# A change to a kernel

A Trainium2 kernel in Tile. Each change is traced through the code before it is run; then its result is given, and at the end why.

## The inputs

From the reference program:

~~~python
D_MODEL = 1024
BATCH = 1
SEQ = 256
DEPTH = 2
DEC_BATCH = 1
DEC_SEQ = 512
PAST_LEN = 128
EPS = 1e-6
NEG_INF = -1e30
Q_BLOCK = 128
CONV_CH = 256
CONV_WIDTH = 31
SGU_CH = 256
SGU_GROUPS = 4
SGU_CHUNK = 128
MLA_HEADS = 4
MLA_Q_RANK = 256
MLA_KV_RANK = 128
MLA_NOPE = 64
MLA_ROPE = 32
MLA_V = 64
MLA_THETA = 10000.0
DIL_GROUPS = ((128, 1), (512, 4), (2048, 16))
N_DIL = 3
DIL_HEADS = 4
DIL_HEAD_DIM = 64
ROPE_THETA = 500000.0
ROPE_DIMS = DIL_HEAD_DIM // 4
N_BRANCH = 4
D_FF = 2816
FFN_CONV_WIDTH = 3
N_A = 2 * CONV_CH
N_B = 2 * SGU_CH
N_C = MLA_Q_RANK + MLA_KV_RANK + MLA_ROPE
N_D = 3 * N_DIL * DIL_HEADS * DIL_HEAD_DIM
N_G = N_BRANCH * D_MODEL
N_IN = N_A + N_B + N_C + N_D + N_G
IN_SPLITS = (N_A, N_A + N_B, N_A + N_B + N_C, N_A + N_B + N_C + N_D)
kernel_name = 'hybrid_gated_encoder'
~~~

The reference program's inputs, by name, type and shape:

~~~text
x_prompt: float32 [1, 256, 1024]
x_sample: float32 [1, 512, 1024]
attn_norm: float32 [2, 1024]
w_in: float32 [2, 1024, 7840]
conv_w: float32 [2, 31, 256]
conv_b: float32 [2, 256]
conv_ln_g: float32 [2, 256]
conv_ln_b: float32 [2, 256]
conv_w_o: float32 [2, 256, 1024]
sgu_ln_g: float32 [2, 256]
sgu_ln_b: float32 [2, 256]
sgu_w_s: float32 [2, 4, 128, 128]
sgu_b_s: float32 [2, 4, 128]
sgu_w_o: float32 [2, 256, 1024]
mla_g_cq: float32 [2, 256]
mla_g_ckv: float32 [2, 128]
mla_w_uq: float32 [2, 256, 384]
mla_w_ukv: float32 [2, 128, 512]
mla_g_qn: float32 [2, 96]
mla_g_kn: float32 [2, 96]
mla_w_o: float32 [2, 256, 1024]
dil_g_qn: float32 [2, 64]
dil_g_kn: float32 [2, 64]
dil_w_o: float32 [2, 256, 1024]
w_out: float32 [2, 1024, 1024]
ffn_norm: float32 [2, 1024]
ffn_w_up: float32 [2, 1024, 5632]
ffn_conv_w: float32 [2, 3, 5632]
ffn_conv_b: float32 [2, 5632]
ffn_w_down: float32 [2, 2816, 1024]
~~~

## The kernel

This version passes the check below. Parts that the changes do not touch are left out, as marked.

~~~python
import math
from contextlib import ExitStack
import numpy as np
import concourse.bass as bass
import concourse.tile as tile
from concourse import mybir
F32 = mybir.dt.float32
F32R = mybir.dt.float32r
I32 = mybir.dt.int32
AF = mybir.ActivationFunctionType
ALU = mybir.AluOpType
AX = mybir.AxisListType
DEPTH = 2
EPS = 1e-6
BIG = 1e30
NS, NP = 512, 256
NT = NS + NP
# ... lines 18 to 24 stand in the diff
HC = {}
def _table(dst, items):
    o = 0
    for name, n in items:
        dst[name] = (o, n)
        o += n
    return o
N_MC = _table(MC, (("conv_w", 62), ("conv_b", 2), ("cln_g", 2), ("cln_b", 2), ("sgu_b", 4), ("gcq", 2), ("gckv", 1), ("mrow", 64), ("drow", 32), ("mcol", 2), ("dcol", 2)))
N_FC = _table(FC, (("an", 8), ("fn", 8), ("fw", 132), ("fb", 44)))
N_HC = _table(HC, (("ident", 128), ("qs", 1), ("m0", 256), ("m2s", 128), ("m1p", 128), ("m2p", 128),
                   ("dc0", 48), ("ds0", 48), ("dc1", 48), ("ds1", 48), ("mc", 96), ("ms", 96)))
N_HK = N_HC - 384
# ... lines 37 to 40 left out
def layer_units(i, l):
    w_in = i["w_in"][l]
    out = []
    def tok(w):
        for k in range(w.shape[0] // 128):
            out.append(w[128 * k:128 * k + 128])
# ... lines 47 to 88 left out
def host_consts():
# ... lines 90 to 104 left out
    dil = np.stack([4 * p, 4 * p + 1, 4 * p + 2, 4 * p + 3, 2 * p, 2 * p + 1], 1)
    for nm, pos in (("0", nat), ("1", dil)):
# ... lines 107 to 147 left out
class Net:
    WB = 11
    RB = 3
    NB = 24
    def __init__(self, ctx, tc, depth, widths, xin, wu, mcd, fcd, mud, hcd, out):
        self.tc, self.nc, self.depth, self.widths = tc, tc.nc, depth, widths
        self.xin, self.wu, self.mcd, self.fcd, self.mud, self.out = xin, wu, mcd, fcd, mud, out
        self.hcd = hcd
        def pool(name, **kw):
            return ctx.enter_context(tc.tile_pool(name=name, bufs=1, **kw))
        self.pc = pool("const")
        self.pw = pool("w")
        self.ph = pool("h")
# ... lines 161 to 163 left out
        self.now = 0.0
        self.fast, self.slow = [], []
        self.ui = self.pi = self.di = 0
        self.live = 0
# ... lines 168 to 170 left out
        self.nrm = {}
# ... lines 172 to 177 left out
    def f(self, name):
        o, n = FC[name]
        return self.fct[:, o:o + n]
    def nm(self, s):
        self.n += 1
        return f"{s}_{self.n}"
    def mm_ps(self):
        return self.pps.tile([128, 1024], F32, tag="mm", name=self.nm("mm"), bufs=2)
    def ps(self, shape=(128, 512)):
        return self.pps.tile(list(shape), F32, tag="ps", name=self.nm("ps"), bufs=4)
    def st(self, n):
        return self.pc.tile([128, n], F32, tag=f"st{(n + 7) // 8}", name=self.nm("st"), bufs=8)
    def b(self, shape=(128, NT), dt=F32):
        return self.ph.tile(list(shape), dt, tag="b", name=self.nm("b"), bufs=self.NB)
    def s(self, n=512):
        return self.pm.tile([128, n], F32, tag="s", name=self.nm("s"), bufs=self.ns)
    def q(self, us):
        self.now += us
        if self.lo_due:
            self.flush_lo()
        self.step(self.now)
    def step(self, t):
        for e in list(self.fast):
            while e[0] <= t:
                try:
                    e[0] = max(e[0], self.now - 2.0) + next(e[1])
                except StopIteration:
                    self.fast.remove(e)
                    break
        if self.slow and self.slow[0][0] <= t:
            e = self.slow[0]
            try:
                e[0] = max(e[0], self.now - 2.0) + next(e[1])
            except StopIteration:
                self.slow.pop(0)
                if self.slow:
                    self.slow[0][0] = self.now
    def go_fast(self, gen, delay=0.0):
        self.fast.append([self.now + delay, gen])
    def go(self, gen):
        e = [self.now, gen]
        self.slow.append(e)
        return e
    def drain(self, e=None):
        while (e in self.slow) if e is not None else (self.slow or self.fast):
# ... lines 223 to 232 stand in the diff
            self.live += 1
            n = self.widths[i % len(self.widths)]
            hi = self.pw.tile([128, n], F32R, tag="whi", name=self.nm("whi"), bufs=self.WB)
            nc.scalar.copy(hi, self.raws[i])
            self.lo_due.append((i, n, hi))
            if len(self.lo_due) > 1:
                self.flush_lo(1)
    def load_raw(self):
        total = self.depth * len(self.widths)
        while self.di < total and self.di < self.pi + self.RB - len(self.lo_due):
            nu = len(self.widths)
            n = self.widths[self.di % nu]
            raw = self.pw.tile([128, n], F32, tag="raw", name=self.nm("raw"), bufs=self.RB)
            self.nc.sync.dma_start(out=raw, in_=self.wu[self.di // nu, self.di % nu, :, 0:n])
            self.raws[self.di] = raw
            self.di += 1
    def flush_lo(self, keep=0):
        nc = self.nc
        while len(self.lo_due) > keep:
            i, n, hi = self.lo_due.pop(0)
            lo = self.pw.tile([128, n], F32R, tag="wlo", name=self.nm("wlo"), bufs=self.WB)
            nc.vector.tensor_sub(lo, self.raws.pop(i), hi.bitcast(F32))
            self.ready[i] = (hi, lo)
            self.load_raw()
    def unit(self):
        if self.ui not in self.ready:
            self.top_up()
            self.flush_lo()
        u = self.ready.pop(self.ui)
        self.ui += 1
        return u
    def release(self):
        self.live -= 1
        self.top_up()
    def split(self, hi, lo, src, scale=1.0):
        nc = self.nc
        if isinstance(scale, float) and scale == 1.0:
            nc.scalar.copy(hi, src)
            nc.vector.tensor_sub(lo, src, hi.bitcast(F32))
        else:
            nc.scalar.activation(hi, src, AF.Identity, scale=scale)
            nc.vector.scalar_tensor_tensor(lo, src, scale, hi.bitcast(F32), op0=ALU.mult, op1=ALU.subtract)
    def fm(self, segs, wts, xs, rel=0):
        nc = self.nc
        K = len(wts)
        us = 3 * sum(c1 - c0 for _, c0, c1 in segs) / 2400.0
        for k in range(K):
            wh, wl = wts[k]
            xh, xl = xs[k]
            for i, (w, x) in enumerate(((wh, xh), (wh, xl), (wl, xh))):
                for ap, c0, c1 in segs:
                    nc.tensor.matmul(ap, w, x[:, c0:c1], start=(k == 0 and i == 0), stop=(k == K - 1 and i == 2))
            if rel and k % rel == rel - 1:
                self.release()
            self.q(us)
    def fm_k(self, units):
# ... lines 289 to 362 stand in the diff
        nc = self.nc
        p = self.ps([128, 2, 128])
        for f in range(2):
            nc.tensor.transpose(p[:, f, :], src[:, 128 * f:128 * f + 128], self.ident)
        for f in range(2):
            self.split(b[f][0][:, 128 * t:128 * t + 128], b[f][1][:, 128 * t:128 * t + 128], p[:, f, :], scale)
    def rope_tables(self, dst, cos, sin, row, n, sc):
# ... lines 370 to 372 left out
        for i, tb in enumerate((cos, sin)):
# ... lines 374 to 377 left out
    def rope(self, r, tab, t, nt, n):
        nc = self.nc
        shp = [128, 2 * nt, 4, 2 * n]
        w = self.pm.tile(shp, F32, tag="rt", name=self.nm("rt"), bufs=1)
# ... lines 382 to 387 left out
    def pipe(self, jobs, w):
        n = len(jobs)
        for i in range(n + 2):
            for group in (((0, 0), (6, 2)), ((1, 0), (3, 1)), ((2, 0), (4, 1), (5, 2))):
                for f, back in group:
                    j = i - back - int(f == 6)
                    if 0 <= j < n:
                        jobs[j][f]()
                yield w / 3.0
        for j in (n - 1,):
# ... lines 398 to 423 stand in the diff
        ms = self.st(12)
        nc.vector.tensor_scalar(ms[:, 0:6], self.css[:, 0:6], 1.0 / 256, EPS, op0=ALU.mult, op1=ALU.add)
        nc.vector.tensor_scalar(ms[:, 6:12], self.css[:, 6:12], 1.0 / 128, EPS, op0=ALU.mult, op1=ALU.add)
        r = self.rsqrt(ms, 12)
        wuq, wuk = self.b(), self.b((128, 512))
        nc.sync.dma_start(out=wuq, in_=self.mud[self.l, :, 0:768])
        nc.sync.dma_start(out=wuk, in_=self.mud[self.l, :, 768:1280])
        tab = self.b((128, 2, 6, 2, 32))
        self.rope_tables(tab, self.h("mc"), self.h("ms"), self.m("mrow"), 16, -(96.0 ** -0.5))
# ... lines 433 to 435 left out
        cT = [self.b() for _ in range(3)]
        gains = (self.m("gcq")[:, 0:1], self.m("gcq")[:, 1:2], self.m("gckv")[:, 0:1])
        for t0, n in SEQS:
            for t in range(t0, t0 + n):
                c = self.cz[t]
# ... lines 441 to 443 left out
            for f in range(3):
                p = self.ps()
                for t in range(n):
                    nc.tensor.transpose(p[:, 128 * t:128 * t + 128], self.cz[t0 + t][:, 128 * f:128 * f + 128],
                                        self.ident)
                nc.scalar.activation(cT[f][:, 128 * t0:128 * (t0 + n)], p[:, 0:128 * n], AF.Identity, scale=gains[f])
                yield 0.7
        v = [self.b((128, 3, 256)) for _ in range(2)]
        qk = []
        held = []
        for t in range(8):
# ... lines 455 to 462 left out
            cols = slice(128 * t, 128 * t + 128)
# ... lines 464 to 472 left out
            ss = self.st(8)
# ... lines 474 to 483 left out
            ms = self.st(8)
# ... lines 485 to 505 left out
        jobs = [self.mla_job(t0, n, t, hh, qkT, v, b) for t0, n in SEQS for t in range(t0, t0 + n) for hh in range(4)]
        yield from self.pipe(jobs, 1.7)
    def mla_job(self, t0, n, t, hh, qkT, v, b):
# ... lines 509 to 527 left out
        def copy():
            e["PT"] = PT = self.s(S)
            pt = e.pop("pt")
            if hh % 2:
                nc.scalar.copy(PT, pt[:, 0:S])
            else:
                nc.vector.tensor_copy(PT, pt[:, 0:S])
            e["r"] = r = self.st(1)
            nc.vector.reciprocal(r, e["l"])
        def value():
            e["po"] = po = self.ps((128, 64))
            PT = e.pop("PT")
            for kb in range(n):
                nc.tensor.matmul(po, PT[:, 128 * kb:128 * kb + 128],
                                 v[(t0 + kb) // 3][:, (t0 + kb) % 3, 64 * hh:64 * hh + 64], start=(kb == 0),
                                 stop=(kb == n - 1))
        def done():
            if hh == 0:
                self.mo = self.pm.tile([128, 256], F32, tag="mo", name=self.nm("mo"), bufs=2)
            nc.vector.tensor_scalar_mul(self.mo[:, 64 * hh:64 * hh + 64], e.pop("po"), e["r"])
            if hh == 3:
                self.go_fast(self.late_bin(b, self.mo, t), 1.0)
        return score, low, expo, turn, copy, value, done
    def late_bin(self, b, o, t, scale=1.0):
        self.to_bin(b, o, t, scale)
        yield 0.0
    def dcols(self, g, t):
        if g == 0:
            return slice(128 * t, 128 * t + 128)
        if t < 4:
            return slice(t, NS, 4)
        return slice(NS + t - 4, NT, 2)
    def dil_proj(self, g):
        nc = self.nc
        us = [self.unit() for _ in range(8)]
        qT = [self.b() for _ in range(2)]
        kT = [self.b() for _ in range(2)]
        for t in range(0, 6, 2):
# ... lines 566 to 590 stand in the diff
        dr = self.st(32)
        nc.vector.tensor_copy(dr, self.m("drow"))
        self.rope_tables(self.dtab[:, 0], self.h("dc0"), self.h("ds0"), self.m("drow"), 8, -0.125)
        self.rope_tables(self.dtab[:, 1], self.h("dc1"), self.h("ds1"), dr, 8, -0.125)
        dcol = self.m("dcol")
        nc.vector.tensor_mul(dcol[:, 0:1], dcol[:, 0:1], self.h("qs")[:, 0:1])
        yield 0.0
    def dil_sum(self, sq, dst):
        self.nc.vector.tensor_reduce(dst, sq.rearrange("p (h d) -> p h d", h=8), axis=AX.X, op=ALU.add)
        yield 0.0
    def dil_norm(self, g, t, ds, ss, qT, kT):
        nc = self.nc
        ms = self.st(16)
        nc.vector.tensor_scalar(ms, ss, 1.0 / 64, EPS, op0=ALU.mult, op1=ALU.add)
        r = self.rsqrt(ms, 16)
        yield 3.0
        ds = [d.rearrange("p (a h d) -> p a h d", a=2, h=4) for d in ds]
        for x in range(2):
            d = ds[x].rearrange("p a h d -> p (a h) d")
            nc.vector.tensor_mul(d, d, r[:, 8 * x:8 * x + 8].unsqueeze(2).broadcast_to([128, 8, 64]))
            self.rope(ds[x][:, :, :, 0:16], self.dtab[:, int(g > 0)], t + x, 1, 8)
            ds[x] = d
        yield 2.5
        dcol = self.m("dcol")
        for x in range(2):
            q = self.ps([128, 4, 128])
            for i in range(4):
                nc.tensor.transpose(q[:, i, :], ds[x][:, 2 * i:2 * i + 2, :], self.ident)
            cols = slice(128 * (t + x), 128 * (t + x) + 128)
            for i in range(2):
                nc.scalar.activation(qT[i][:, cols], q[:, i, :], AF.Identity, scale=dcol[:, 0:1])
                nc.vector.tensor_scalar_mul(kT[i][:, cols], q[:, 2 + i, :], dcol[:, 1:2])
            yield 0.7
    def dil_attn(self, g, qT, kT, v):
# ... lines 625 to 644 left out
        jobs = []
# ... lines 646 to 652 left out
    def dil_job(self, g, si, t0, n, i0, nt, par, qT, kT, v, vs, sh):
        nc = self.nc
        if g == 0:
            lo, hi = max(0, 128 * i0 - 64), min(128 * n, 128 * i0 + 192)
# ... lines 657 to 660 left out
            ts = ((t0 + i0, 128 * t0 + lo),)
        else:
            mk = self.h("m0")[:, 64:192] if (g, si) == (1, 0) else self.h(f"m{g}" + "sp"[si])
            W = 128
            ts = tuple((t, 128 * t) for t in (t0 + i0, t0 + i0 + 1))
# ... lines 666 to 683 left out
        def expo():
            P = e["P"]
            for x in range(nt):
                for y in range(2):
                    nc.scalar.activation(P[:, 2 * x + y, :], P[:, 2 * x + y, :], AF.Exp,
                                         bias=sh["om"][:, x, y, par:par + 1], scale=-1.0,
                                         accum_out=sh["ol"][:, x, y, par:par + 1])
# ... lines 691 to 700 left out
        def copy():
            pt = e.pop("pt")
            e["PT"] = PT = self.s().rearrange("p (a q) -> p a q", a=4)
            if W == 192:
                for z, (a, c, _) in enumerate(blocks):
                    nc.vector.tensor_copy(PT[0:c - a, 2 * z:2 * z + 2, :], pt[0:c - a, 2 * z:2 * z + 2, :])
            else:
                nc.vector.tensor_copy(PT, pt)
        def value():
            PT = e.pop("PT")
            e["po"] = po = self.ps([128, nt, 2, 64])
            for x, (t, _) in enumerate(ts):
                for y in range(2):
                    hc = slice(64 * (2 * y + par), 64 * (2 * y + par) + 64)
# ... lines 715 to 733 left out
    def dil_merge(self):
# ... lines 735 to 745 left out
        for t in range(6):
# ... lines 747 to 750 left out
            mn = self.st(4)
            nc.vector.tensor_tensor(mn, nmx[:, 0, :], nmx[:, 1, :], op=ALU.min)
            nc.vector.tensor_tensor(mn, mn, nmx[:, 2, :], op=ALU.min)
            e = self.st(12)
            e3 = e.rearrange("p (g h) -> p g h", g=3)
            nc.vector.tensor_tensor(e3, mn.unsqueeze(1).broadcast_to([128, 3, 4]), nmx, op=ALU.subtract)
            nc.scalar.activation(e, e, AF.Exp)
            yield 1.0
            el = self.st(12).rearrange("p (g h) -> p g h", g=3)
            nc.vector.tensor_mul(el, e3, sx[:, :, 0:4])
            L = self.st(4)
            nc.vector.tensor_reduce(L, el.rearrange("p g h -> p h g"), axis=AX.X, op=ALU.add)
            rl = self.st(4)
            nc.vector.reciprocal(rl, L)
            w = self.st(12).rearrange("p (g h) -> p g h", g=3)
# ... lines 766 to 775 left out
    def conv_proj(self):
        nc = self.nc
        hc = [self.b() for _ in range(2)]
        for f in range(2):
            pa = self.mm_ps()
# ... lines 781 to 792 stand in the diff
        acc = [self.b() for _ in range(2)]
        w = self.m("conv_w")
        b2 = self.st(6)
        nc.vector.tensor_scalar_mul(b2[:, 0:2], self.m("conv_b"), 2.0)
        nc.vector.tensor_scalar_mul(b2[:, 2:4], self.m("cln_g"), 0.5)
        nc.vector.tensor_scalar_mul(b2[:, 4:6], self.m("cln_b"), 0.5)
        for f in range(2):
            nc.vector.tensor_scalar(acc[f], hc[f], w[:, 31 * f + 15:31 * f + 16], b2[:, f:f + 1],
                                    op0=ALU.mult, op1=ALU.add)
            yield 1.0
            for k in range(31):
# ... lines 804 to 806 left out
                for c0, c1 in ((0, NS), (NS, NT)):
                    o0, o1 = max(c0, c0 - d), min(c1, c1 - d)
                    nc.vector.scalar_tensor_tensor(acc[f][:, o0:o1], hc[f][:, o0 + d:o1 + d],
                                                   w[:, 31 * f + k:31 * f + k + 1], acc[f][:, o0:o1],
                                                   op0=ALU.mult, op1=ALU.add)
                yield 1.3
        mv = self.st(12)
        ct = []
        for t in range(6):
            p = self.ps([128, 2, 128])
# ... lines 817 to 821 left out
            nc.scalar.copy(c.rearrange("p (f q) -> p f q", f=2), p)
# ... lines 823 to 826 left out
            ct.append(c)
        ms = self.st(6)
        nc.vector.tensor_scalar_add(ms, mv.rearrange("p (t a) -> p t a", a=2)[:, :, 1], 4 * EPS)
        r = self.rsqrt(ms, 6)
        yield 1.5
        self.bins[0] = b = self.bin_tiles()
        for t in range(6):
            nc.vector.tensor_scalar(ct[t], ct[t], mv[:, 2 * t:2 * t + 1], r[:, t:t + 1], op0=ALU.subtract,
                                    op1=ALU.mult)
        yield 1.0
        for t0, n in SEQS:
            S = 128 * n
            cols = slice(128 * t0, 128 * (t0 + n))
            for f in range(2):
                p = self.ps()
# ... lines 842 to 844 left out
                nc.scalar.activation(y, p[:, 0:S], AF.Identity, scale=self.m("cln_g")[:, f:f + 1],
                                     bias=self.m("cln_b")[:, f:f + 1])
                th = self.s(S)
                nc.scalar.activation(th, p[:, 0:S], AF.Tanh, scale=b2[:, 2 + f:3 + f], bias=b2[:, 4 + f:5 + f])
                yield 1.5
                nc.vector.scalar_tensor_tensor(y, th, 1.0, y, op0=ALU.add, op1=ALU.mult)
                self.split(b[f][0][:, cols], b[f][1][:, cols], y, 0.5)
                yield 1.0
    def sgu(self):
        us = [self.unit() for _ in range(8)]
        self.bins[1] = b = self.bin_tiles()
# ... lines 856 to 872 stand in the diff
        yield 0.8
        nc.scalar.activation(q, q, AF.Tanh, scale=math.sqrt(2.0 / math.pi))
        yield 0.8
        nc.vector.scalar_tensor_tensor(u, q, 1.0, u, op0=ALU.add, op1=ALU.mult)
        bs = self.st(6)
        nc.vector.bn_stats(bs, u[:, 256:512])
        mv = self.st(2)
        nc.vector.bn_aggr(mv, bs)
        ms = self.st(1)
        nc.vector.tensor_scalar_add(ms, mv[:, 1:2], 4 * EPS)
        r = self.rsqrt(ms, 1)
        yield 1.5
        vv = u[:, 256:512]
        nc.vector.tensor_scalar(vv, vv, mv[:, 0:1], r, op0=ALU.subtract, op1=ALU.mult)
        nc.gpsimd.tensor_mul(vv, vv, self.sln[:, 0:256])
        nc.gpsimd.tensor_add(vv, vv, self.sln[:, 256:512])
        yield 3.0
        ws = self.ws
        po = self.ps([128, 4, 64])
        for g in range(4):
            nc.tensor.matmul(po[:, g, :], ws[:, 128 * g:128 * g + 128], vv[:, 64 * g:64 * g + 64], start=True,
                             stop=True)
        yield 0.5
        y = self.s(256)
        nc.vector.tensor_add(y.rearrange("p (g d) -> p g d", g=4), po,
                             self.m("sgu_b").unsqueeze(2).broadcast_to([128, 4, 64]))
        nc.gpsimd.tensor_mul(y, y, u[:, 0:256])
        yield 2.0
        self.to_bin(b, y, t, 0.5)
        yield 0.0
    def gating(self, bi, first, last):
        nc = self.nc
        b = self.bins[bi]
        for m in range(8):
            p = self.mm_ps()
            us = [self.unit(), self.unit()]
            if m % 2 == 0:
# ... lines 910 to 916 stand in the diff
                    [(wo[0][:, o + 128 * k:o + 128 * k + 128], wo[1][:, o + 128 * k:o + 128 * k + 128])
                     for k in range(2)], b, rel=2 * (m % 2))
            nc.vector.scalar_tensor_tensor(t, t, 1.0, y[:, 0:NT], op0=ALU.add, op1=ALU.mult)
            if first:
                self.acc.append(t)
# ... lines 922 to 924 left out
            if last:
                hi, lo = self.b(dt=F32R), self.b(dt=F32R)
                self.mg.append((hi, lo))
                self.go_fast(self.late_split(hi, lo, a), 2.0)
                self.acc[m] = None
        self.bins[bi] = None
    def late_split(self, hi, lo, a):
        nc = self.nc
        nc.scalar.activation(hi, a, AF.Identity, scale=0.5)
# ... lines 934 to 944 stand in the diff
        self.xs = []
        self.norm_begin()
        src = self.xin if self.l == 0 else self.xsp
        for m in range(8):
            x = self.b()
            nc.sync.dma_start(out=x, in_=src[m])
            self.xs.append(x)
# ... lines 952 to 961 stand in the diff
                    p = self.ps()
                else:
                    if i % 4 == 0:
# ... lines 965 to 974 stand in the diff
        n = c1 - c0
        nc.vector.scalar_tensor_tensor(u[:, c0 + 1:c1], z[:, 0:n - 1], w[:, 3 * col:3 * col + 1], u[:, c0 + 1:c1],
                                       op0=ALU.mult, op1=ALU.add)
        nc.vector.scalar_tensor_tensor(u[:, c0:c1 - 1], z[:, 1:n], w[:, 3 * col + 2:3 * col + 3], u[:, c0:c1 - 1],
                                       op0=ALU.mult, op1=ALU.add)
    def ffn_mid(self, u, z, col):
        self.nc.scalar.activation(u, z, AF.Identity, scale=self.f("fw")[:, 3 * col + 1:3 * col + 2],
                                  bias=self.f("fb")[:, col:col + 1])
    def ffn_half(self, col):
# ... lines 984 to 989 stand in the diff
        return u
    def ffn_first(self, cols):
# ... lines 992 to 1001 stand in the diff
    def ffn_glu(self, a, b, hi, lo):
        nc = self.nc
        t = self.s(NT)
        nc.scalar.activation(t, a, AF.Tanh, scale=0.5)
        yield 1.2
        nc.vector.scalar_tensor_tensor(t, t, 1.0, a, op0=ALU.add, op1=ALU.mult)
        nc.gpsimd.tensor_mul(t, t, b)
        yield 3.0
        nc.scalar.activation(hi, t, AF.Identity, scale=0.5)
        yield 1.2
        nc.vector.scalar_tensor_tensor(lo, t, 0.5, hi.bitcast(F32), op0=ALU.mult, op1=ALU.subtract)
        yield 0.0
    def ffn(self):
# ... lines 1015 to 1017 left out
        for si, step in enumerate(FF_ORDER):
            j0, n = FF_GROUPS[int(step[1])]
            if step[0] == "u":
                for j in range(j0, j0 + n):
# ... lines 1022 to 1024 left out
                        a, b = self.ffn_half(j), self.ffn_half(NFF + j)
                    gs[j] = self.b(dt=F32R), self.b(dt=F32R)
                    self.go_fast(self.ffn_glu(a, b, *gs[j]), 0.5)
                continue
            last = si == len(FF_ORDER) - 1
            xs = [gs.pop(j) for j in range(j0, j0 + n)]
# ... lines 1031 to 1045 stand in the diff
                    self.fm(self.full(p), us, xs_, rel)
                    nc.vector.tensor_add(x, x, p[:, 0:NT])
# ... lines 1048 to 1054 stand in the diff
        return fct
    def run(self):
        nc, tc = self.nc, self.tc
        self.xsp = self.pd.tile([8, 128, NT], F32, tag="xsp", name="xsp", bufs=1)
        self.hc = self.pc.tile([128, N_HK], F32, tag="hc", name="hc")
        self.ident = self.h("ident")
        self.ones = self.pc.tile([128, 128], F32, tag="ones", name="ones")
        self.mhalf = self.pc.tile([128, 16], F32, tag="mhalf", name="mhalf")
        nc.vector.memset(self.ones, 1.0)
# ... lines 1064 to 1111 stand in the diff
        nc, pm = self.nc, self.pm
        self.mct = pm.tile([128, N_MC], F32, tag="mc", name=self.nm("mc"))
        nc.sync.dma_start(out=self.mct, in_=self.mcd[self.l])
        self.do = self.pd.tile([3, NT, 264], F32, tag="do", name=self.nm("do"), bufs=2)
        self.rc = self.b((128, 384))
        nc.sync.dma_start(out=self.rc, in_=self.hcd[:, N_HK:N_HC])
        self.dtab = pm.tile([128, 2, 2, 6, 2, 16], F32, tag="dtab", name=self.nm("dtab"))
# ... lines 1119 to 1122 left out
        self.go_fast(self.dil_tables(), 14.0)
        hc = self.conv_proj()
# ... lines 1125 to 1130 left out
        ea = self.go(self.conv_post(hc))
        del hc, t
# ... lines 1133 to 1141 left out
def build(tc, depth, widths, xin, wu, mcd, fcd, mud, hcd, out):
# ... lines 1143 to 1146 left out
def pack(inputs, depth=DEPTH):
    i = {k: np.asarray(v) for k, v in inputs.items()}
    x = np.concatenate([i["x_sample"][0], i["x_prompt"][0]], axis=0)
    xin = np.ascontiguousarray(x.T).reshape(8, 128, NT)
    us = [layer_units(i, l) for l in range(depth)]
# ... lines 1152 to 1176 left out
~~~

## The check

Each version is built for the chip and then run in the instruction-level simulator with its race detector on. The run must end, and the outputs must be finite and agree with the reference within bounds. A version can fail by a data race, a semaphore race, a deadlock, NaN or inf, wrong values, a read of memory that it has not written, or a refusal by the build. The simulator fills memory that was never written with NaN and refuses most reads of bytes that still belong to an earlier tile. Tile gives a tile its slot at its first write; tiles of one tag take their slots in the order in which the code first writes them, while other ready work may be reordered; a deadlock over slots is found when the kernel is built.

## Change 1, to the kernel above

~~~diff
--- before.py
+++ after.py
@@ -18,7 +18,7 @@
 SEQS = ((0, 4), (4, 2))
 GATE_ORDER = (2, 1, 3, 0)
 NFF = 22
-FF_GROUPS = ((0, 4), (4, 4), (8, 4), (12, 4), (16, 4), (20, 2))
+FF_GROUPS = ((0, 2), (2, 4), (6, 4), (10, 4), (14, 4), (18, 4))
 FF_ORDER = ("u0", "u1", "d0", "u2", "d1", "u3", "d2", "u4", "d3", "u5", "d4", "d5")
 MC = {}
 FC = {}
@@ -223,10 +223,10 @@
             t = min([x[0] for x in self.fast] + [x[0] for x in self.slow[:1]])
             self.now = max(self.now, t)
             self.step(self.now)
-    def top_up(self):
+    def top_up(self, n=WB):
         nc = self.nc
         total = self.depth * len(self.widths)
-        while self.pi < total and self.live < self.WB:
+        while self.pi < total and self.live < n:
             self.load_raw()
             i = self.pi
             self.pi += 1
@@ -289,74 +289,98 @@
         return [(u[0][:, 128 * k:128 * k + 128], u[1][:, 128 * k:128 * k + 128]) for u in units for k in range(4)]
     def full(self, p):
         return ((p[:, 0:NS], 0, NS), (p[:, NS:NT], NS, NT))
-    def tm(self, ap, cols, wts, rel=0):
+    def tm(self, outs, wts, rel=0):
         nc = self.nc
         n = wts[0][0].shape[-1]
         for k in range(8):
             hh, hl = self.hs[k]
             wh, wl = wts[k]
-            for i, (x, w) in enumerate(((hh, wh), (hh, wl), (hl, wh))):
-                nc.tensor.matmul(ap, x[:, cols], w, start=(k == 0 and i == 0), stop=(k == 7 and i == 2))
+            for ap, cols in outs:
+                for i, (x, w) in enumerate(((hh, wh), (hh, wl), (hl, wh))):
+                    nc.tensor.matmul(ap, x[:, cols], w, start=(k == 0 and i == 0), stop=(k == 7 and i == 2))
             if rel and k % rel == rel - 1:
                 self.release()
-            self.q(3 * n / 2400.0)
+            self.q(3 * n * len(outs) / 2400.0)
     def rsqrt(self, ms, n):
         r = self.st(n)
         self.nc.gpsimd.tensor_tensor(r, ms, self.mhalf[:, 0:n], op=ALU.pow)
         return r
     def norm_begin(self):
         t = self.pc.tile([128, NT], F32, tag="ssq", name=self.nm("ssq"))
-        self.ssq = {0: t[:, 0:NS], NS: t[:, NS:NT]}
-    def norm_add(self, k, x, c0, c1):
-        nc = self.nc
+        self.ssq = t
+        self.rbc = t
+        self.rt = {0: self.pc.tile([128, 8], F32, tag="rt0", name=self.nm("rt0"), bufs=2),
+                   NS: self.pc.tile([128, 4], F32, tag="rt1", name=self.nm("rt1"), bufs=2)}
+        self.xg = {0: [], NS: []}
+        self.hs = [(self.ph.tile([128, NT], F32R, tag="hh", name=self.nm("hh"), bufs=8),
+                    self.ph.tile([128, NT], F32R, tag="hl", name=self.nm("hl"), bufs=8)) for _ in range(8)]
+    def x_gen(self, k, x, g, c0, c1):
+        nc = self.nc
+        hi, lo = (t[:, c0:c1] for t in self.hs[k])
+        nc.scalar.activation(hi, x[:, c0:c1], AF.Identity, scale=g[:, k:k + 1])
         if k == 0:
-            nc.scalar.activation(self.ssq[c0], x[:, c0:c1], AF.Square)
+            nc.scalar.activation(self.ssq[:, c0:c1], x[:, c0:c1], AF.Square)
         else:
             t = self.s(c1 - c0)
             nc.scalar.activation(t, x[:, c0:c1], AF.Square)
-            nc.vector.tensor_add(self.ssq[c0], self.ssq[c0], t)
-    def norm_tiles(self):
-        self.hs = [(self.ph.tile([128, NT], F32R, tag="hh", name=self.nm("hh"), bufs=8),
-                    self.ph.tile([128, NT], F32R, tag="hl", name=self.nm("hl"), bufs=8)) for _ in range(8)]
-    def norm_gen(self, xs, g, c0, c1):
-        nc = self.nc
-        n = (c1 - c0) // 128
+        yield 0.9
+        nc.vector.scalar_tensor_tensor(lo, x[:, c0:c1], g[:, k:k + 1], hi.bitcast(F32), op0=ALU.mult,
+                                       op1=ALU.subtract)
+        if k:
+            nc.gpsimd.tensor_add(self.ssq[:, c0:c1], self.ssq[:, c0:c1], t)
+    def x_in(self, k, x, g, c0, c1):
+        e = [self.now, self.x_gen(k, x, g, c0, c1)]
+        self.xg[c0].append(e)
+        e[0] += next(e[1])
+        self.fast.append(e)
+    def run_out(self, e, n=None):
+        if any(x is e for x in self.fast):
+            for _ in e[1]:
+                if n is not None and e[2] >= n:
+                    return
+            self.fast = [x for x in self.fast if x is not e]
+    def x_done(self, c0):
+        for e in self.xg[c0]:
+            self.run_out(e)
+        self.xg[c0] = []
+    def norm_gen(self, c0, dil, e):
+        nc = self.nc
+        n = 4 if c0 == 0 else 2
+        self.x_done(c0)
+        cols = [slice(c0 + 128 * t, c0 + 128 * t + 128) for t in range(n)]
+        if dil:
+            cols += [slice(c0 + t, c0 + 128 * n, n) for t in range(n)]
         stp = self.ps()
-        for t in range(n):
-            nc.tensor.matmul(stp[:, t:t + 1], self.ssq[c0][:, 128 * t:128 * t + 128], self.ones[:, 0:1],
-                             start=True, stop=True)
-        ms = self.st(n)
-        nc.vector.tensor_scalar(ms, stp[:, 0:n], 1.0 / 1024, EPS, op0=ALU.mult, op1=ALU.add)
-        r = self.rsqrt(ms, n)
-        yield 1.5
-        dg = self.s(c1 - c0)
+        for i, c in enumerate(cols):
+            nc.tensor.matmul(stp[:, i:i + 1], self.ssq[:, c], self.ones[:, 0:1], start=True, stop=True)
+        w = len(cols)
+        ms = self.st(w)
+        nc.vector.tensor_scalar(ms, stp[:, 0:w], 1.0 / 1024, EPS, op0=ALU.mult, op1=ALU.add)
+        r = self.rt[c0]
+        nc.gpsimd.tensor_tensor(r[:, 0:w], ms, self.mhalf[:, 0:w], op=ALU.pow)
+        e[2] = 1
+        yield 5.5
+        dg = self.s(128 * n)
         for t in range(n):
             nc.vector.tensor_scalar_mul(dg[:, 128 * t:128 * t + 128], self.ident, r[:, t:t + 1])
+        yield 1.0
+        bc = self.ps()
+        nc.tensor.matmul(bc[:, 0:128 * n], self.ones, dg, start=True, stop=True)
         yield 0.5
-        bc = self.ps()
-        nc.tensor.matmul(bc[:, 0:c1 - c0], self.ones, dg, start=True, stop=True)
-        yield 0.3
-        prev = None
-        for k in range(8):
-            t = self.s(c1 - c0)
-            nc.vector.scalar_tensor_tensor(t, xs[k][:, c0:c1], g[:, k:k + 1], bc[:, 0:c1 - c0],
-                                           op0=ALU.mult, op1=ALU.mult)
-            hi, lo = self.hs[k][0][:, c0:c1], self.hs[k][1][:, c0:c1]
-            nc.scalar.copy(hi, t)
-            if prev:
-                prev[0].tensor_sub(prev[1], prev[2], prev[3].bitcast(F32))
-            prev = (nc.gpsimd if k in (1, 3, 5) else nc.vector, lo, t, hi)
-            yield 0.5
-        prev[0].tensor_sub(prev[1], prev[2], prev[3].bitcast(F32))
-    def norm(self, xs, g, c0, delay=0.0):
-        self.nrm[c0] = [self.now + delay, self.norm_gen(xs, g, c0, NS if c0 == 0 else NT)]
-        self.fast.append(self.nrm[c0])
-    def finish(self, c0):
-        e = self.nrm.pop(c0, None)
-        if e and any(x is e for x in self.fast):
-            for _ in e[1]:
-                pass
-            self.fast = [x for x in self.fast if x is not e]
+        nc.scalar.copy(self.rbc[:, c0:c0 + 128 * n], bc[:, 0:128 * n])
+    def norm(self, c0, dil, delay):
+        e = [self.now + delay, None, 0]
+        e[1] = self.norm_gen(c0, dil, e)
+        self.nrm[c0] = e
+        self.fast.append(e)
+    def finish(self, c0, n=None):
+        e = self.nrm.get(c0)
+        if e and not (n is not None and e[2] >= n):
+            self.run_out(e, n)
+    def r_of(self, g, t):
+        r, n, i = (self.rt[0], 4, t) if t < 4 else (self.rt[NS], 2, t - 4)
+        i += n * int(g > 0)
+        return r[:, i:i + 1]
     def bin_tiles(self):
         return [(self.b(dt=F32R), self.b(dt=F32R)) for _ in range(2)]
     def to_bin(self, b, src, t, scale=1.0):
@@ -398,26 +422,27 @@
             jobs[j][6]()
     def mla_proj(self):
         nc = self.nc
-        self.finish(0)
         us = [self.unit() for _ in range(8)]
         self.cz = []
         self.css = self.st(12)
         self.kr = self.st(6)
-        for t in range(6):
-            if t == 4:
-                self.finish(NS)
-                self.xs = None
-            if t % 2 == 0:
-                pp = self.mm_ps()
-            p = pp[:, 512 * (t % 2):512 * (t % 2) + 512]
-            self.tm(p[:, 0:416], slice(128 * t, 128 * t + 128), us, rel=int(t == 5))
-            c = self.b((128, 416))
-            nc.scalar.copy(c, p[:, 0:416])
-            j = self.s(256)
-            nc.scalar.activation(j, c[:, 0:256], AF.Square, accum_out=self.css[:, t:t + 1])
-            nc.scalar.activation(j[:, 0:128], c[:, 256:384], AF.Square, accum_out=self.css[:, 6 + t:7 + t])
-            nc.scalar.activation(j[:, 128:160], c[:, 384:416], AF.Square, accum_out=self.kr[:, t:t + 1])
-            self.cz.append(c)
+        for ts in ((0, 1, 2, 3), (4, 5)) if self.l == 0 else ((0, 1), (2, 3), (4, 5)):
+            c0 = NS * int(ts[0] == 4)
+            self.x_done(c0)
+            if self.l == 0 and c0:
+                ps = [self.ps() for _ in ts]
+            else:
+                ps = [p[:, o:o + 512] for p in [self.mm_ps() for _ in ts[::2]] for o in (0, 512)]
+            self.tm([(p[:, 0:416], slice(128 * t, 128 * t + 128)) for t, p in zip(ts, ps)], us, rel=int(ts[-1] == 5))
+            self.finish(c0, 1)
+            for t, p in zip(ts, ps):
+                c = self.b((128, 416))
+                nc.scalar.activation(c, p[:, 0:416], AF.Identity, scale=self.r_of(0, t))
+                j = self.s(256)
+                nc.scalar.activation(j, c[:, 0:256], AF.Square, accum_out=self.css[:, t:t + 1])
+                nc.scalar.activation(j[:, 0:128], c[:, 256:384], AF.Square, accum_out=self.css[:, 6 + t:7 + t])
+                nc.scalar.activation(j[:, 128:160], c[:, 384:416], AF.Square, accum_out=self.kr[:, t:t + 1])
+                self.cz.append(c)
     def mla(self):
         nc = self.nc
         yield 1.0
@@ -566,25 +591,26 @@
             p = self.mm_ps()
             ss = self.st(16)
             ds = []
+            zs = [p[:, 0:512], p[:, 512:1024]]
+            self.tm([(zs[x], self.dcols(g, t + x)) for x in range(2)], us, rel=int(t == 4))
             for x in range(2):
-                z = p[:, 512 * x:512 * x + 512]
-                self.tm(z, self.dcols(g, t + x), us, rel=int(t + x == 5))
+                r = self.r_of(g, t + x)
                 sq = self.s()
-                nc.scalar.activation(sq, z, AF.Square)
+                nc.scalar.activation(sq, zs[x], AF.Square, scale=r)
                 d = self.b((128, 512))
-                nc.scalar.copy(d, z)
+                nc.scalar.activation(d, zs[x], AF.Identity, scale=r)
                 ds.append(d)
-                self.go_fast(self.dil_sum(sq, ss[:, 8 * x:8 * x + 8]), 0.8)
-            self.go_fast(self.dil_norm(g, t, ds, ss, qT, kT), 1.0)
+                self.go_fast(self.dil_sum(sq, ss[:, 8 * x:8 * x + 8]), 0.8 + 0.6 * x)
+            self.go_fast(self.dil_norm(g, t, ds, ss, qT, kT), 2.0)
         us = [self.unit() for _ in range(4)]
         wts = [(u[0][:, 256 * k:256 * k + 256], u[1][:, 256 * k:256 * k + 256]) for u in us for k in range(2)]
         v = [self.b((128, 3, 256)) for _ in range(2)]
-        for t in range(6):
-            if t % 3 == 0:
-                pp = self.mm_ps()
-            p = pp[:, 256 * (t % 3):256 * (t % 3) + 256]
-            self.tm(p, self.dcols(g, t), wts, rel=2 * int(t == 5))
-            nc.scalar.copy(v[t // 3][:, t % 3, :], p)
+        for t in range(0, 6, 2):
+            p = self.mm_ps()
+            self.tm([(p[:, 512 * x:512 * x + 256], self.dcols(g, t + x)) for x in range(2)], wts, rel=2 * int(t == 4))
+            for x in range(2):
+                nc.scalar.activation(v[(t + x) // 3][:, (t + x) % 3, :], p[:, 512 * x:512 * x + 256], AF.Identity,
+                                     scale=self.r_of(g, t + x))
         return qT, kT, v
     def dil_tables(self):
         nc = self.nc
@@ -781,12 +807,16 @@
             self.fm(self.full(pa), self.fm_k([self.unit(), self.unit()]), self.hs, rel=4)
             pg = self.mm_ps()
             self.fm(self.full(pg), self.fm_k([self.unit(), self.unit()]), self.hs, rel=4)
+            self.finish(0)
+            self.finish(NS)
             t = self.b()
-            nc.scalar.activation(t, pg[:, 0:NT], AF.Tanh, scale=0.5)
+            nc.vector.tensor_mul(t, pg[:, 0:NT], self.rbc)
+            nc.scalar.activation(t, t, AF.Tanh, scale=0.5)
             self.go_fast(self.conv_glu(hc[f], t, pa), 1.2)
         return hc
     def conv_glu(self, hc, t, pa):
         self.nc.vector.scalar_tensor_tensor(hc, t, 1.0, pa[:, 0:NT], op0=ALU.add, op1=ALU.mult)
+        self.nc.gpsimd.tensor_mul(hc, hc, self.rbc)
         yield 0.0
     def conv_post(self, hc):
         nc = self.nc
@@ -856,17 +886,18 @@
         self.sln, self.ws = self.b((128, 512)), self.b((128, 512))
         self.nc.sync.dma_start(out=self.sln, in_=self.mud[self.l, :, 1280:1792])
         self.nc.sync.dma_start(out=self.ws, in_=self.mud[self.l, :, 1792:2304])
-        for t in range(6):
-            if t % 2 == 0:
-                pp = self.mm_ps()
-            p = pp[:, 512 * (t % 2):512 * (t % 2) + 512]
-            self.tm(p, slice(128 * t, 128 * t + 128), us, rel=int(t == 5))
-            self.go_fast(self.sgu_tile(t, p, b))
+        for t in range(0, 6, 2):
+            p = self.mm_ps()
+            self.tm([(p[:, 512 * x:512 * x + 512], slice(128 * (t + x), 128 * (t + x) + 128)) for x in range(2)], us,
+                    rel=int(t == 4))
+            for x in range(2):
+                self.go_fast(self.sgu_tile(t + x, p[:, 512 * x:512 * x + 512], b), 2.0 * x)
     def sgu_tile(self, t, p, b):
         nc = self.nc
         q, u = self.s(), self.b((128, 512))
-        nc.scalar.activation(q, p, AF.Square)
-        nc.scalar.copy(u, p)
+        r = self.r_of(0, t)
+        nc.scalar.activation(q, p, AF.Square, scale=r)
+        nc.scalar.activation(u, p, AF.Identity, scale=r)
         yield 0.8
         nc.vector.tensor_scalar(q, q, 0.044715, 1.0, op0=ALU.mult, op1=ALU.add)
         nc.vector.tensor_mul(q, q, u)
@@ -910,7 +941,8 @@
                 wo = self.unit()
             self.fm(self.full(p), self.fm_k(us), self.hs, rel=4)
             t = self.b()
-            nc.scalar.activation(t, p[:, 0:NT], AF.Tanh, scale=0.5)
+            nc.vector.tensor_mul(t, p[:, 0:NT], self.rbc)
+            nc.scalar.activation(t, t, AF.Tanh, scale=0.5)
             y = self.mm_ps()
             o = 256 * (m % 2)
             self.fm(self.full(y),
@@ -934,11 +966,11 @@
         yield 1.2
         nc.vector.scalar_tensor_tensor(lo, a, 0.5, hi.bitcast(F32), op0=ALU.mult, op1=ALU.subtract)
         yield 0.0
-    def x_update(self, ps, xt, m, c0, c1):
-        self.nc.vector.tensor_add(xt[:, c0:c1], xt[:, c0:c1], ps)
+    def x_update(self, ps, x, m, g, c0, c1):
+        self.nc.vector.tensor_add(x[:, c0:c1], x[:, c0:c1], ps)
         for a, b in ((0, NS), (NS, NT)):
             if c0 <= a and b <= c1:
-                self.norm_add(m, xt, a, b)
+                self.x_in(m, x, g, a, b)
     LAG = 5
     def proj_out(self):
         nc = self.nc
@@ -952,10 +984,10 @@
         for m in range(8 - self.LAG):
             p = self.mm_ps()
             self.fm(self.full(p), self.fm_k([self.unit(), self.unit()]), self.mg, rel=4)
-            self.x_update(p[:, 0:NT], self.xs[m], m, 0, NT)
+            self.x_update(p[:, 0:NT], self.xs[m], m, self.f("fn"), 0, NT)
         jobs = [(m, self.fm_k([self.unit(), self.unit()]), self.mg, self.xs[m], 4) for m in range(8 - self.LAG, 8)]
-        self.lagged(jobs)
-    def lagged(self, jobs, fin=None):
+        self.lagged(jobs, self.f("fn"), False)
+    def lagged(self, jobs, g, dil, fin=None):
         for c0, c1 in ((0, NS), (NS, NT)):
             for i, (m, us, xs, x, rel) in enumerate(jobs):
                 if c0 == 0:
@@ -965,10 +997,10 @@
                         pp = self.mm_ps()
                     p = pp[:, 256 * (i % 4):256 * (i % 4) + 256]
                 self.fm(((p[:, 0:c1 - c0], c0, c1),), us, xs, rel if c0 else 0)
-                self.x_update(p[:, 0:c1 - c0], x, m, c0, c1)
+                self.x_update(p[:, 0:c1 - c0], x, m, g, c0, c1)
                 if fin:
                     fin(m, x, c0, c1)
-            self.finish_cols(c0)
+            self.norm(c0, dil, 4.5)
     def ffn_conv(self, u, z, col, c0, c1):
         nc = self.nc
         w = self.f("fw")
@@ -984,6 +1016,7 @@
         u = self.s(NT)
         p = self.mm_ps()
         self.fm(self.full(p), self.fm_k([self.unit(), self.unit()]), self.hs, 4)
+        self.nc.vector.tensor_mul(p[:, 0:NT], p[:, 0:NT], self.rbc)
         self.ffn_mid(u, p[:, 0:NT], col)
         for c0, c1 in ((0, NS), (NS, NT)):
             self.ffn_conv(u, p[:, c0:c1], col, c0, c1)
@@ -992,10 +1025,12 @@
         wts = [self.fm_k([self.unit(), self.unit()]) for _ in cols]
         us = [self.s(NT) for _ in cols]
         for c0, c1 in ((0, NS), (NS, NT)):
-            self.finish(c0)
+            self.x_done(c0)
             for col, w, u in zip(cols, wts, us):
                 z = self.ps()
                 self.fm(((z[:, 0:c1 - c0], c0, c1),), w, self.hs, 4 * int(c0 > 0))
+                self.finish(c0)
+                self.nc.vector.tensor_mul(z[:, 0:c1 - c0], z[:, 0:c1 - c0], self.rbc[:, c0:c1])
                 self.ffn_mid(u[:, c0:c1], z[:, 0:c1 - c0], col)
                 self.ffn_conv(u, z, col, c0, c1)
         return us
@@ -1031,15 +1066,16 @@
             if not last:
                 for m in range(8):
                     p = self.mm_ps()
-                    self.fm(self.full(p), self.fm_k([self.unit()]), xs, 4)
+                    o = n * (m % (4 // n))
+                    if o == 0:
+                        us = self.fm_k([self.unit()])
+                    self.fm(self.full(p), us[o:o + n], xs, n * int(o + n == 4))
                     nc.vector.tensor_add(self.xs[m], self.xs[m], p[:, 0:NT])
                 continue
             self.drain()
             jobs = []
             for m in range(8):
-                if m % 2 == 0:
-                    us = self.fm_k([self.unit()])
-                jobs.append((m, us[2 * (m % 2):2 * (m % 2) + 2], xs, self.xs[m], 2 * (m % 2)))
+                jobs.append((m, self.fm_k([self.unit()]), xs, self.xs[m], 4))
             if last_l:
                 for m, us, xs_, x, rel in jobs:
                     p = self.mm_ps()
@@ -1048,7 +1084,7 @@
                     nc.sync.dma_start(out=self.out[m], in_=x)
             else:
                 self.norm_begin()
-                self.lagged(jobs, lambda m, x, c0, c1: nc.sync.dma_start(out=self.xsp[m, :, c0:c1], in_=x[:, c0:c1]))
+                self.lagged(jobs, self.nan, True, lambda m, x, c0, c1: nc.sync.dma_start(out=self.xsp[m, :, c0:c1], in_=x[:, c0:c1]))
     def load_fc(self, l):
         fct = self.pc.tile([128, N_FC], F32, tag="fc", name=self.nm("fc"), bufs=2)
         self.nc.sync.dma_start(out=fct, in_=self.fcd[l])
@@ -1064,48 +1100,36 @@
         nc.vector.memset(self.mhalf, -0.5)
         with tc.tile_pool(name="first", bufs=1) as pm:
             self.pm, self.ns = pm, 4
+            self.fct = self.load_fc(0)
             self.norm_begin()
-            self.xs = []
-            self.xs = [self.b() for _ in range(8)]
+            xs = [self.b() for _ in range(8)]
             for c0, c1 in ((0, NS), (NS, NT)):
                 for k in range(8):
-                    nc.sync.dma_start(out=self.xs[k][:, c0:c1], in_=self.xin[k, :, c0:c1])
-                if c0 == 0:
-                    self.fct = self.load_fc(0)
-                    nc.sync.dma_start(out=self.hc[:, 0:128], in_=self.hcd[:, 0:128])
-                    self.load_raw()
-            nc.sync.dma_start(out=self.hc[:, 128:N_HK], in_=self.hcd[:, 128:N_HK])
-            self.norm_tiles()
+                    nc.scalar.dma_start(out=xs[k][:, c0:c1], in_=self.xin[k, :, c0:c1])
             for c0, c1 in ((0, NS), (NS, NT)):
                 for k in range(8):
-                    self.norm_add(k, self.xs[k], c0, c1)
-                self.norm(self.xs, self.f("an"), c0, 5.0 * int(c0 > 0))
-                if c0 == 0:
-                    self.finish(c0)
-                    self.top_up()
-                    self.flush_lo()
+                    if c0 == 0:
+                        self.top_up(k + 1)
+                        self.flush_lo()
+                    self.x_in(k, xs[k], self.f("an"), c0, c1)
+                    if c0 == 0 and k == 3:
+                        nc.sync.dma_start(out=self.hc[:, 0:128], in_=self.hcd[:, 0:128])
+                    self.x_done(c0)
+                self.norm(c0, True, 30.0)
+            nc.sync.dma_start(out=self.hc[:, 128:N_HK], in_=self.hcd[:, 128:N_HK])
         for l in range(self.depth):
             self.l = l
             nfct = self.load_fc(l + 1) if l + 1 < self.depth else None
             with tc.tile_pool(name=f"mix{l}", bufs=1) as pm:
                 self.pm, self.ns = pm, 7
                 self.mixer()
-                def fin(c0):
-                    if c0 == 0:
-                        self.norm_tiles()
-                    self.norm(self.xs, self.f("fn"), c0, 5.0 * int(c0 > 0))
-                self.finish_cols = fin
                 self.proj_out()
                 self.mg = None
-                self.finish(0)
             with tc.tile_pool(name=f"ffn{l}", bufs=1) as pm:
                 self.pm, self.ns = pm, 7
-                def fin2(c0):
-                    if c0 == 0:
-                        self.norm_tiles()
+                if nfct is not None:
                     o, n = FC["an"]
-                    self.norm(self.xs, nfct[:, o:o + n], c0, 5.0 * int(c0 > 0))
-                self.finish_cols = fin2
+                    self.nan = nfct[:, o:o + n]
                 self.ffn()
             self.fct = nfct
     def mixer(self):
~~~

### Trace

1. The diff in order.
- `FF_GROUPS` puts the group of 2 first; `FF_ORDER` is unchanged.
- `top_up(n=WB)` gains a limit.
- `tm` takes several outputs per k.
- `norm_begin` makes one `ssq` tile, also named `rbc`, plus `rt0`/`rt1` and the `hh`/`hl` tiles.
- `x_gen`, `x_in`, `run_out`, `x_done`, `norm_gen`, `finish` and `r_of` replace the old norm; `hs` now holds g·x without the row factor.
- `mla_proj`, `dil_proj` and `sgu` scale by `r_of` on evacuation; `conv_proj`, `gating` and the ffn multiply by `rbc`.
- `x_update` and `lagged` start `x_in` and `norm`.
- The `ffn` down loop and `run` (ACT-queue DMAs, no `finish(0)`) are rewritten.

2. PSUM grouping in `tm`. Could one output's start clear another's partial sum? The first group of layer 0 takes two `mm_ps()` tiles, giving four slices of 512 fp32, one 2 KiB bank each; 416 columns stay inside. The dilated v outputs start at 0 and 512, which are different banks. The Trainium skill's PSUM page says that a start clears only its own bank. In `stp` up to eight single-column matmuls share a bank, each with start and stop, and none accumulates. No fault.

3. Are the row factors indexed correctly? For c0=0, `cols` holds four natural slices and then `slice(t, 512, 4)`; for NS, two natural and then `slice(512+t, 768, 2)`. `dcols` names the same sets. `r_of(1, 2)` gives column 6 of `rt0`; `r_of(1, 5)` gives i=1+2=3 of `rt1`. Widths 8 and 4 fit the tiles, and `mhalf` has 16 columns.

4. `ssq` and `rbc` are one tile. Could the copy destroy sums still needed? The copy to `rbc[:, c0:...]` follows the `stp` matmuls in one generator, and the other sequence uses other columns. The next `norm_begin` comes in `proj_out`, after the gating reads are traced, or after `self.drain()` in the ffn. The tag has one slot, so the first Square waits for the old readers. Each column is written by k=0 before any add. `rbc` readers in the mixer follow `finish(0)` and `finish(NS)` in `conv_proj`; `ffn_first` calls `finish(c0)` before its multiply, and `ffn_half` follows both. The printed uses are ordered.

5. Is r written before use in `mla_proj`? In layer 0, `norm(c0, True, 30.0)` is pending. Four tiles cost 3·416·4/2400=2.08 us per k, about 16.6 us, so `finish(0, 1)` runs the generator to its first yield, after the pow. `run_out` returns with the entry still in `fast`; the remainder runs at 30 or in `conv_proj`. In layer 1 the pairs (0,1), (2,3), (4,5) find `e[2]` set or set it. `x_done` precedes each `tm`, so `lo` is traced before the matmuls.

6. Generator bookkeeping. Could `self.fast.remove(e)` fail after `x_done` inside `step`? The `x_gen` entries precede their norm in the list, so the copied iteration has already passed them. At k=0, `t` is unbound but guarded by `if k:`. `x_gen` takes `lo` from `hs[k]` before its yield.

7. Pool lifetime. In layer 0's ffn end, the NS pass has 8 jobs of 4 k at 0.32 us, 10.24 us. `norm(0)` starts at 4.8, is due again at 10.0, and at 10.24 writes `dg` from the ffn pool; its matmul is traced in the next mixer. In `proj_out` the NS pass is 5·8·0.32=12.8 us and `norm(0)` ends by 11.52, but job m=7 leaves a Square tile whose add comes after the mix pool closes. Is such a late access fatal? The kernel before the change did the same at its ffn end: 8·2·0.32=5.12 us, k=5 traced at 4.8, and the subtraction reading that `s` tile traced only in the next mixer. That version passes, and a release depends on all accessors. The late readers need only `ssq`, `ones` and a `ps` slot, none of which waits for the new pool's tiles. This is the riskiest place, though no cycle appears.

8. Held references. `xs` stays a local in `run`, and `self.xs = None` is gone. Could slots stay held? The passing `mla_job` keeps `e["r"]` in all 24 jobs, although `st1` has 8 slots, so a Python reference does not hold a slot. The eight `b` slots go after the `x_gen` reads.

9. Weights. In `first`, `top_up(k + 1)` makes one unit per k, eight in all, each followed by `flush_lo`; `mla_proj` takes exactly eight. Its last group releases one per k. At the ffn end 8 jobs hold 8 units, below 11, and rel=4 releases one each. For d0, n=2: m=0 gives o=0 and rel 0; m=1 gives o=2 and rel 2, one release per unit. For n=4, o=0 and rel=4. Units for d0 and d5 sum to 4+8, as before. The host packing lines are left out, so their handling of a leading group of 2 is not shown.

10. `b` slots in the ffn. After u0, u1: 4+8 tiles; d0 leaves 8; u2 makes 16, plus 8 `xs` is 24=NB. u5 with group 4 pending also gives 24, the same peak as the middle groups had before. No growth beyond it.

11. Operands. `nc.vector.tensor_mul(p[:, 0:NT], p[:, 0:NT], self.rbc)` has one PSUM input and an fp32 PSUM output, which is legal. The gpsimd adds and multiplies touch SBUF only. Scale operands are [128,1]. `z`, `stp` and `bc` take three of four `ps` slots in `ffn_first`. In layer 0's second mla group, two `ps` outputs plus `stp` are three.

12. Values. tanh(0.5·pg·r) and (tanh+1)·pa·r equal the old form; Square with scale r gives the squared normalized value; `bn_stats` sees scaled u. `dil_sum` entries at 0.8 and 1.4 precede `dil_norm` at 2.0 in list order. The delayed `sgu_tile` reads `rt` before any replacement.

13. Weighing. No printed line leads to a certain failure. The riskiest access is the `dg` or Square tile read after its pool closes, covered by release after all accessors and by the same pattern in the passing kernel. The unseen packing and slot timing remain. The forecast is a pass.

Verdict before the run: it passes the check (chance of passing: 75 in 100).

### Result

The version deadlocked.

~~~text
DeadlockException: Deadlock detected!
Tile whi_63_193 (needed by I-194, InstTensorCopy from kernel.py::236) is waiting for a slot of tag 'whi' of pool 'w' (bufs=11); all of that tag's slots are held by whi_32_131, whi_33_133, whi_36_139, whi_39_145, whi_42_151, whi_45_157, whi_48_163, whi_51_169, whi_54_175, whi_57_181, whi_60_187.
Tile raw_68_203 (needed by I-204, InstDMACopy from kernel.py::246) is waiting for a slot of tag 'raw' of pool 'w' (bufs=3); all of that tag's slots are held by raw_59_185, raw_62_191, raw_65_197.
If the tiles on a line above must be live at the same time, raise bufs= for their tag or give some of them another tag.
  line 1196, in kernel: with tile.TileContext(nc) as tc:
~~~

## Trying a fix

The message names two waiting tiles. `whi_63` waits while eleven `whi` tiles, `whi_32` to `whi_60`, hold all slots; `raw_68` waits behind `raw_59`, `raw_62` and `raw_65`. The name counter gives 32, 33, then steps of 3, so `whi_63` is the twelfth unit, and its source is `raw_59`. All twelve come from one call, `top_up(1)`. The change named the limit `n`, but the loop body sets `n = self.widths[i % len(self.widths)]`; from the second pass `self.live < n` compares with a column width. The loop passes 11 before any matmul or `release()` is traced. Step 9 counted one unit per k and missed this. The limit needs a name that the loop never assigns; renaming the parameter also protects the default `WB` call in `release()`. No other printed method overwrites its limit.

~~~diff
--- before.py
+++ after.py
@@ -224,8 +224,8 @@
             self.now = max(self.now, t)
             self.step(self.now)
-    def top_up(self, n=WB):
+    def top_up(self, cap=WB):
         nc = self.nc
         total = self.depth * len(self.widths)
-        while self.pi < total and self.live < n:
+        while self.pi < total and self.live < cap:
             self.load_raw()
             i = self.pi
~~~

With `cap` untouched, `top_up(k + 1)` makes one unit per k, eight before `mla_proj`. Its first release lowers `live` to 7 and refills to 11; the twelfth `whi` tile then follows the last matmuls of unit 0, so a slot can come free. The patch adds no tile. What the deadlock hid remains: the left-out packing for a leading group of 2, and the late reads of `s` tiles after their pool closes. A pass is likely. Chance of passing: 82 in 100.

The patched version passed the check.

The pass confirms that the overwritten bound was the fault, and the rename cures it: `top_up(k + 1)` now stops at its argument, and the default again at `WB`. It adds no ordering and takes back no part of the change. The run passes with the packing and late reads that the forecast feared, but tests none of them alone; the patched version was not run on a chip. The printed code shows no second place to mend.

## Why change 1 failed

The rule is that a loop bound meant to stay fixed for a call must keep its value between tests, and it comes from the code itself. Before the change the test read `self.live < self.WB`, an attribute that the loop never assigns, so the local `n` could safely hold a width. Why the work that would free the slots could not overtake the stalled copy is likely the order on the scalar engine; the message names no such edge.

On a chip. The build stops while the instructions are being ordered, so no program exists and nothing reaches a chip.

On a chip. The build stops while the instructions are being ordered, so no program exists and nothing reaches a chip.

The trace in hindsight. Step 9 went wrong: "`top_up(k + 1)` makes one unit per k, eight in all". It took the argument as fixed for the call and did not run the loop a second time, although the assignment to `n` is printed just after `self.live += 1`. Step 1 had noted "`top_up(n=WB)` gains a limit" without looking for other uses of `n`.

The same step's "8 units, below 11" at the ffn end also rested on the bound, since calls with the default from `unit` and `release` overwrite it too. Step 13's "No printed line leads to a certain failure" was therefore false. Steps 10 and 13 looked for pressure on `b` tiles and at pool closing, while the failing tag was `whi`. In the patched version step 9's count of one unit per k holds.

To carry over. When a change gives a loop bound a new name, look for assignments to that name in the loop body and run the test a second time. Where the bound guards a tile tag, count the tiles written before any of them has had its last reader against `bufs`; above it, ask whether such a reader can run while the next write waits. Here the subtraction in `flush_lo` reads a `whi` tile early, but the slot stays held for the matmuls.
